# A change to a kernel

A Trainium2 kernel in Tile for eight cores. Each change is traced through the code before it is run; then its result is given, and at the end why.

## The inputs

From the reference program:

~~~python
D_MODEL = 1024
BATCH = 1
SEQ = 512
DEPTH = 2
N_META = 16
D_CONV = D_MODEL
CONV_WIDTH = 31
D_RWKV = D_MODEL
HEAD_SIZE = 64
N_RWKV_HEADS = D_RWKV // HEAD_SIZE
RANK_W = 64
RANK_A = 64
RANK_G = 128
D_FF = 2816
LN_EPS = 1e-5
GN_EPS = 64e-5
ALPHA = (2 * DEPTH) ** 0.25
BETA = (8 * DEPTH) ** -0.25
RWKV_COLS = 3 * D_RWKV + RANK_W + RANK_A + RANK_G
N_IN = 2 * D_CONV + RWKV_COLS + 2 * D_MODEL
kernel_name = "hybrid_conformer_rwkv7_macaron_deepnorm"
_drawn_inputs = setup_float32
def setup_float32(seed: int = 0) -> dict:
    key = jax.random.key(0)
    ks = iter(jax.random.split(key, 40))
    nrm = lambda shape, s: jax.random.normal(next(ks), shape, jnp.float32) * s
    gain = lambda shape: 1.0 + nrm(shape, 0.02)
    D, F, Ld = D_MODEL, D_FF, DEPTH
    return {
        "x": nrm((BATCH, SEQ, D), 1.0),
        "meta_tokens": nrm((N_META, D), 1.0),
        "ln1_g": gain((Ld, D)), "ln1_b": nrm((Ld, D), 0.02),
        "ffn1_wg": nrm((Ld, D, F), D ** -0.5),
        "ffn1_wu": nrm((Ld, D, F), D ** -0.5),
        "ffn1_wd": nrm((Ld, F, D), F ** -0.5 * BETA),
        "w_in": nrm((Ld, D, N_IN), D ** -0.5),
        "time_mix": jax.random.uniform(next(ks), (Ld, RWKV_COLS), jnp.float32),
        "conv_w": nrm((Ld, CONV_WIDTH, D_CONV), CONV_WIDTH ** -0.5),
        "conv_b": nrm((Ld, D_CONV), 0.02),
        "conv_ln_g": gain((Ld, D_CONV)), "conv_ln_b": nrm((Ld, D_CONV), 0.02),
        "conv_wo": nrm((Ld, D_CONV, D), D_CONV ** -0.5),
        "w0": jax.random.uniform(next(ks), (Ld, D_RWKV), jnp.float32, -6.0, 1.0),
        "w_up": nrm((Ld, RANK_W, D_RWKV), 0.5 * RANK_W ** -0.5),
        "a0": nrm((Ld, D_RWKV), 0.1),
        "a_up": nrm((Ld, RANK_A, D_RWKV), RANK_A ** -0.5),
        "g_up": nrm((Ld, RANK_G, D_RWKV), RANK_G ** -0.5),
        "k_k": 0.85 + nrm((Ld, D_RWKV), 0.02),
        "k_a": gain((Ld, D_RWKV)),
        "r_k": nrm((Ld, N_RWKV_HEADS, HEAD_SIZE), 0.1),
        "lnx_g": gain((Ld, D_RWKV)), "lnx_b": nrm((Ld, D_RWKV), 0.02),
        "rwkv_wo": nrm((Ld, D_RWKV, D), D_RWKV ** -0.5),
        "w_out": nrm((Ld, D, D), D ** -0.5 * BETA),
        "ln2_g": gain((Ld, D)), "ln2_b": nrm((Ld, D), 0.02),
        "ffn2_wg": nrm((Ld, D, F), D ** -0.5),
        "ffn2_wu": nrm((Ld, D, F), D ** -0.5),
        "ffn2_wd": nrm((Ld, F, D), F ** -0.5 * BETA),
        "ln3_g": gain((Ld, D)), "ln3_b": nrm((Ld, D), 0.02),
    }
def setup_float32(seed=0):
    import zlib
    import numpy as np
    out = dict(_drawn_inputs(seed))
    spreads = {}
    factors = {'conv_b': 8.0,
     'conv_ln_g': 8.0,
     'conv_ln_b': 8.0,
     'w_up': 8.0,
     'a0': 8.0,
     'k_k': 8.0,
     'k_a': 8.0,
     'lnx_g': 8.0,
     'lnx_b': 8.0}
    for name, (base, spread) in spreads.items():
        noise = np.random.default_rng([zlib.crc32(name.encode()), seed]).standard_normal(out[name].shape)
        drawn = base * np.exp(spread * noise) if base else spread * noise
        out[name] = __import__('jax').numpy.asarray(drawn.astype(out[name].dtype))
    for name, factor in factors.items():
        out[name] = (out[name] * factor).astype(out[name].dtype)
    return out
def setup_inputs():
    return {k: jnp.asarray(v).astype(jnp.bfloat16) for k, v in setup_float32(0).items()}
~~~

## The kernel

This version passes the check below. Parts that the changes do not touch are left out, as marked.

~~~python
import math
import ml_dtypes
import numpy as np
import concourse.bass as bass
from concourse import mybir
AF = mybir.ActivationFunctionType
ALU = mybir.AluOpType
BF = mybir.dt.bfloat16
F32 = mybir.dt.float32
I32 = mybir.dt.int32
G8 = [list(range(8))]
AX = ("core_a", "core_b", "hbm")
P = 128
D = 1024
KT = 8
FS = 352
NTOK = 528
META = 16
C = 88
PIECES = [(0, 264), (264, 264)]
ALPHA = 4.0 ** 0.25
LN_EPS = 1e-5
# ... lines 23 to 28 stand in the diff
    s = {}
    for f in ("ffn1", "ffn2"):
# ... lines 31 to 39 left out
def _consts():
    cols = []
    off = {}
    def add(name, a):
        b = np.zeros((P, a.shape[1]), np.float32)
        b[: a.shape[0]] = a
        off[name] = (sum(x.shape[1] for x in cols), a.shape[1])
        cols.append(b)
    eye = np.eye(P)
    bd = np.kron(np.eye(2), np.ones((64, 64)))
    add("ident", eye)
    add("ones", np.full((P, P), 1.0 / D))
# ... lines 52 to 65 left out
    r = np.ones((P, max(t for _, t in PIECES)))
# ... lines 67 to 69 left out
def kernel(tc, ins, outs):
    nc = tc.nc
    V, S, T_, GP, SY = nc.vector, nc.scalar, nc.tensor, nc.gpsimd, nc.sync
# ... lines 73 to 75 left out
    from contextlib import ExitStack
    with ExitStack() as es:
        cp = es.enter_context(tc.sbuf_pool(name="cst", bufs=1))
# ... lines 79 to 81 left out
        def sb(shape, dt, tag, bufs=2):
            return sp.tile(shape, dt, name=tag, tag=tag, bufs=NBUF.get(tag, bufs))
        def big(rows, cols):
            return sp.tile([P, 2112], BF, name="big", tag="big", bufs=4)[:rows, :cols]
# ... lines 86 to 99 stand in the diff
        cst = cp.tile([P, NCST], BF, name="cst")
        xin = wp.tile([P, 4, D], BF, name="xin", tag="o_w_out", bufs=1)
        xme = cp.tile([META, D], BF, name="xme")
        vrA = cp.tile([P, P], BF, name="vrA")
        vrB = cp.tile([32, P], BF, name="vrB")
        vrC = cp.tile([62, P], BF, name="vrC")
        def K(name, rows=P):
            o, w = coff[name]
            return cst[:rows, o : o + w]
        def dma(out, in_, eng=None, after=None):
            i = (eng or SY).dma_start(out=out, in_=in_)
            if after is not None:
                tc.add_manual_dep(
                    i.ins, after.name,
                    mybir.DependencyInfo(mybir.DependencyClass.Sync, mybir.DependencyReason.DATA),
                    reason="throttle",
                )
            return i
        dma(xme[:], ins["meta_tokens"][:, :])
        for j in range(4):
            dma(xin[:, j, :], ins["x"][0, j * P : (j + 1) * P, :])
            if j == 0:
                dma(cst[:], cdram[:, :])
        def later(key, out, in_):
            pend.append((key, lambda after: dma(out, in_, after=after)))
        def load_ffn(l, f):
            key = "ffn%d%s" % (l, f)
            alt = (l, f) == (1, "ffn1")
            gu = wp.tile([P, 2, KT, FS], BF, name="gu", tag="o_conv_wo" if alt else "gu", bufs=1)
            wg, wu = gu[:, 0], gu[:, 1]
            wd = wp.tile([P, 3, D], BF, name="wd", tag="o_rwkv_wo" if alt else "wd", bufs=1)
            for hf in range(2):
                for w, nm in ((wg, "_wg"), (wu, "_wu")):
                    k0 = 4 * hf
                    later(key, w[:, k0 : k0 + 4], ins[f + nm][l, k0 * P : (k0 + 4) * P].rearrange("(k p) f -> p k f", p=P))
            later(key, wd[:, 0:2, :], ins[f + "_wd"][l, 0:256].rearrange("(k p) f -> p k f", p=P))
            later(key, wd[:96, 2, :], ins[f + "_wd"][l, 256:352])
            ffnw[l, 0 if f == "ffn1" else 1] = (wg, wu, wd, key)
        SEC = [3072, 2048, 4096, 0, 1024, 5376, 6400]
        def load_mix(l):
            key = "mix%d" % l
            wi = wp.tile([P, 7, KT, P], BF, name="wi", tag="wi", bufs=1)
            wl = wp.tile([P, KT, 256], BF, name="wl", tag="wl", bufs=1)
            wup = wp.tile([P, P], BF, name="wup", tag="wup", bufs=1)
            gup = wp.tile([P, P], BF, name="gup", tag="gup", bufs=1)
            later(key, wl[:], ins["w_in"][l, :, 5120:5376].rearrange("(k p) f -> p k f", p=P))
            later(key, wup[0:64, :], ins["w_up"][l])
            later(key, wup[64:128, :], ins["a_up"][l])
            later(key, gup[:], ins["g_up"][l])
            for s, o in enumerate(SEC):
                later(key, wi[:, s], ins["w_in"][l, :, bass.ds(spid * P + o, P)].rearrange("(k p) f -> p k f", p=P))
            mixw[l] = (wi, wl, wup, gup, key)
        def load_out(l):
            key = "out%d" % l
            r = []
            for nm in ("conv_wo", "rwkv_wo", "w_out"):
                w = wp.tile([P, KT, D], BF, name="o_" + nm, tag="o_" + nm, bufs=1)
                v = ins[nm][l].rearrange("(k p) f -> p k f", p=P)
                for q in range(4):
                    later(key, w[:, 2 * q : 2 * q + 2, :], v[:, 2 * q : 2 * q + 2, :])
                r.append(w)
            outw[l] = (*r, key)
# ... lines 162 to 164 left out
        load_ffn(0, "ffn1")
        flush("ffn0ffn1")
        V.memset(vrB[:], 0.0)
        for j, nm in enumerate(("ln1_g", "ln1_b", "ln2_g", "ln2_b", "ln3_g", "ln3_b", "conv_ln_g", "conv_ln_b")):
            dma(vrA[16 * j : 16 * j + 16, :], ins[nm][:, :].rearrange("l (a b) -> (l a) b", b=P), GP)
        for j, nm in enumerate(("w0", "a0", "k_k", "k_a", "r_k", "lnx_g", "lnx_b", "conv_b")):
            src = ins[nm][:, :, :].rearrange("l h n -> l (h n)") if nm == "r_k" else ins[nm][:, :]
            dma(vrB[2 * j : 2 * j + 2, :], src, GP)
        for l in range(2):
            v = ins["time_mix"][l, 0:3072].rearrange("(s d) -> s d", d=D)
            dma(vrB[16 + 3 * l : 19 + 3 * l, :], v[:, bass.ds(gpid * P, P)], GP)
        dma(vrB[22:26, :], ins["time_mix"][:, 3072:3328].rearrange("l (a b) -> l a b", b=P), GP)
        dma(vrC[:], ins["conv_w"][:, :, :].rearrange("l t c -> (l t) c"), GP)
        load_mix(0)
        flush("mix0")
        h0T = wp.tile([P, KT, NTOK], BF, name="h0T", tag="o_rwkv_wo", bufs=1)
        def tr_in(src, rows, col):
            pt = ps(BF)
            for k in range(KT):
                T_.transpose(pt[:, k * P : k * P + rows], src[:rows, k * P : (k + 1) * P], K("ident")[:rows, :rows])
            v = pt[:].rearrange("p (k t) -> p k t", k=KT)[:, :, :rows]
            return v, h0T[:, :, col : col + rows]
        v, o = tr_in(xme, META, 0)
        V.tensor_copy(o, v)
        for j in range(4):
            v, o = tr_in(xin[:, j, :], P, META + j * P)
            if j % 2 == 0:
                V.tensor_copy(o, v)
            else:
                S.copy(o, v)
        vA = cp.tile([P, P], F32, name="vA")
        vB = cp.tile([P, 32], F32, name="vB")
        vC = cp.tile([P, 2, 4, 8], BF, name="vC")
        vD = cp.tile([P, 32], F32, name="vD")
        wcv = [cp.tile([P, 32, 32], BF, name="wcv%d" % l) for l in range(2)]
        def vecA(v, l):
            return vA[:, v * 16 + l * 8 : v * 16 + l * 8 + 8]
        NB = {n: j for j, n in enumerate(("w0", "a0", "k_k", "k_a", "r_k", "lnx_g", "lnx_b", "conv_b"))}
# ... lines 203 to 205 left out
        def vectors():
            pt = ps(BF)
            T_.transpose(pt[:, 0:P], vrA[:], K("ident"))
            V.tensor_copy(vA[:], pt[:, 0:P])
            pt = ps(BF)
            T_.transpose(pt[:, 0:32], vrB[:], K("ident")[:32, :32])
            V.tensor_copy(vB[:], pt[:, 0:32])
            V.tensor_scalar(vD[:, 0:4], vB[:, 0:4], scalar1=0.5, scalar2=None, op0=ALU.mult)
            V.tensor_scalar(vD[:, 4:6], vB[:, 6:8], scalar1=0.5, scalar2=None, op0=ALU.mult)
            V.tensor_scalar(vD[:, 6:8], vB[:, 6:8], scalar1=-0.5, scalar2=1.0, op0=ALU.mult, op1=ALU.add)
            V.tensor_scalar(vD[:, 16:26], vB[:, 16:26], scalar1=-1.0, scalar2=1.0, op0=ALU.mult, op1=ALU.add)
            pt = ps(BF)
            T_.transpose(pt[:, 0:62], vrC[:], K("ident")[:62, :62])
            cw = cp.tile([P, 2, 32], BF, name="cw")
            V.memset(cw[:], 0.0)
            V.tensor_scalar(cw[:, :, 0:31], pt[:, 0:62].rearrange("p (l t) -> p l t", l=2), scalar1=0.5, scalar2=None, op0=ALU.mult)
            for j in range(4):
                for g in range(4):
                    GP.tensor_copy(
                        vC[32 * j : 32 * j + 32, :, g, :],
                        cw[32 * g : 32 * g + 32, :, :].rearrange("p l (q j) -> p l q j", j=4)[:, :, :, j],
                    )
            for l in range(2):
                GP.tensor_tensor(
                    wcv[l][:],
                    K("eye4").unsqueeze(1).broadcast_to([P, 32, 32]),
                    vC[:, l].rearrange("p g q -> p (g q)").unsqueeze(2).broadcast_to([P, 32, 32]),
                    op=ALU.mult,
                )
        def rn(ap, n):
            return ap.rearrange("p (r n) -> p r n", n=n)
        def exchange(pi, out, in_, **kw):
            with tc.collective(replica_groups=G8, shared_outs=[out], sems=1, stream="p%d" % pi) as cc:
# ... lines 239 to 244 stand in the diff
            y = sb([P, N], F32, tag + "y", 3)[:rows]
            V.tensor_scalar(y.bitcast(I32), x.bitcast(I32), scalar1=-0.5, scalar2=1597463007.0, op0=ALU.mult, op1=ALU.add)
# ... lines 247 to 252 left out
        hs = [None] * len(PIECES)
        def norm(x, xb, n, l, gi, bi, out):
            mp = ps()
            for k in range(KT):
                T_.matmul(mp[:, :n], lhsT=K("ones"), rhs=xb[:, k, :], start=k == 0, stop=k == KT - 1)
            xc = sb([P, KT, n], F32, "xc")
# ... lines 259 to 271 stand in the diff
            wg, wu, wd, key = ffnw[l, f]
            flush(key)
            ff = []
            for m, (c0, M) in enumerate(MT):
# ... lines 276 to 281 stand in the diff
                S.activation(th[:M], g[:M, :T], AF.Tanh, scale=0.5)
                V.scalar_tensor_tensor(th[:M], th[:M], 1.0, g[:M, :T], op0=ALU.add, op1=ALU.mult)
# ... lines 284 to 290 stand in the diff
                for m, (c0, M) in enumerate(MT):
                    T_.matmul(y[:, :T], lhsT=wd[:M, m, o * P : (o + 1) * P], rhs=ff[m][:M], start=m == 0, stop=m == 2)
                if o % 2 == 0:
# ... lines 294 to 301 stand in the diff
            n = T // 8
# ... lines 303 to 309 stand in the diff
            x = sb([P, KT, n], F32, "lx")
            smv = sm[:, :T].rearrange("p (k n) -> p k n", n=n)
            V.scalar_tensor_tensor(x[:], smv, scale, hs[pi][:], op0=ALU.mult, op1=ALU.add)
            xb = sb([P, KT, n], BF, "b")
# ... lines 314 to 320 stand in the diff
            GP.tensor_scalar(h[:], hb[:, 0:KT, :], scalar1=ALPHA, scalar2=0.0, op0=ALU.mult, op1=ALU.add)
            hs[pi] = h
            if lowrank:
                wl = mixw[l][1]
                lp = ps()
                for i in range(2):
                    for k in range(KT):
# ... lines 328 to 334 stand in the diff
        state = {}
        def mix_in(pi, l, hT):
            t0, T = PIECES[pi]
            n = T // 8
            nch = T // C
            wi, wl, wup, gup, key = mixw[l]
            flush(key)
            def proj(s):
                z = ps()
                for k in range(KT):
                    T_.matmul(z[:, :T], lhsT=wi[:, s, k, :], rhs=hT[:, :, k, :], start=k == 0, stop=k == KT - 1)
                return z
            def tmix(key, src, col, dt, out=None):
                zt = zprev.pop((l, key), None)
                if zt is None:
                    zt = sb([P, 1 + T], BF, "zt%s" % key, 2)
# ... lines 351 to 353 left out
                if len(src.shape) == 3:
                    S.activation(rn(zt[:, 1:], n), src, AF.Identity, scale=tm)
                else:
                    S.activation(zt[:, 1:], src, AF.Identity, scale=tm)
                if pi + 1 < len(PIECES):
                    zn = sb([P, 1 + PIECES[pi + 1][1]], BF, "zt%s" % key, 2)
                    S.copy(zn[:, 0:1], zt[:, T : T + 1])
                    zprev[l, key] = zn
                o = sb([P, T], dt, "f" if dt == F32 else "b")
                if len(src.shape) == 3:
                    V.scalar_tensor_tensor(rn(o[:], n), src, ot, rn(zt[:, 0:T], n), op0=ALU.mult, op1=ALU.add)
# ... lines 365 to 367 left out
            za = tmix("lw", hT[:, :, KT, :], 22 + 2 * l, BF)
            zg = tmix("lg", hT[:, :, KT + 1, :], 23 + 2 * l, BF)
# ... lines 370 to 381 stand in the diff
            cs = sb([P, T], F32, "f")
            V.tensor_tensor_scan(cs[:], K("rst")[:, :T], ld[:], 0.0, op0=ALU.mult, op1=ALU.add)
# ... lines 384 to 386 left out
            S.activation(ec[:, :, 1:], cs3, AF.Exp)
            ei = sb([P, nch, C], F32, "f")
            S.activation(ei[:], cs3, AF.Exp, scale=-1.0)
            ta = sb([P, T], F32, "f")
# ... lines 391 to 412 stand in the diff
            inv = sb([C, nch, 2], F32, "inv")
            V.tensor_scalar(inv[:], n2[:C, : 2 * nch].rearrange("p (c h) -> p c h", h=2), scalar1=1e-24, scalar2=None, op0=ALU.max)
            V.reciprocal(inv[:], inv[:])
            minv = sb([C, 2, nch, C], BF, "minv", 2)
            for h in range(2):
                V.tensor_tensor(
                    minv[:, h],
                    K("msu", C).unsqueeze(1).broadcast_to([C, nch, C]),
                    inv[:, :, h].unsqueeze(2).broadcast_to([C, nch, C]),
                    op=ALU.mult,
# ... lines 423 to 428 stand in the diff
            V.scalar_tensor_tensor(at[:], c3(kh), -1.0, ec[:, :, 0:C], op0=ALU.mult, op1=ALU.mult)
# ... lines 430 to 435 stand in the diff
            V.tensor_tensor(rt[:], c3(rm), ec[:, :, 1:], op=ALU.mult)
            ecC = ec[:, :, C : C + 1].broadcast_to([P, nch, C])
            bh = sb([P, nch, C], BF, "b")
# ... lines 439 to 450 stand in the diff
            for c in range(nch):
                pt = ps(BF)
                for q, srct in enumerate((at[:, c, :], vm[:, c * C : (c + 1) * C], bh[:, c, :], kh2[:, c, :])):
# ... lines 454 to 459 stand in the diff
                for h in range(2):
                    a = ps()
                    hp = slice(64 * h, 64 * h + 64)
# ... lines 463 to 476 stand in the diff
            for b in LEVELS:
                last = b == LEVELS[-1]
                z = sb([C, 2, nch, C], BF, "tz")
                for h in range(2):
                    a = ps()
# ... lines 482 to 487 stand in the diff
                        if tt is None:
                            GP.tensor_tensor(t2[:, h], z[:, h], Ib, op=ALU.add)
                        else:
                            a = ps()
                            for c in range(nch):
                                cc_ = slice(c * C, (c + 1) * C)
                                T_.matmul(a[:C, cc_], lhsT=I, rhs=tt[:, h, c, :], start=True, stop=False)
                                T_.matmul(a[:C, cc_], lhsT=ttT[:, h, c, :], rhs=z[:, h, c, :], start=False, stop=True)
                            S.copy(t2[:, h], a[:C, :T].rearrange("p (c t) -> p c t", t=C))
                t2T = sb([C, 2, nch, C], BF, "ttT")
                for h in range(2):
                    a = ps()
# ... lines 500 to 514 stand in the diff
                for h in range(2):
                    T_.matmul(a[:C, h * 128 : (h + 1) * 128], lhsT=ttT[:, h, c, :], rhs=rhs_t[:, c, h, :], start=True, stop=True)
                V.tensor_tensor(
                    wu_[:, c].rearrange("p w h d -> p h w d"),
# ... lines 519 to 524 stand in the diff
            Uc = lambda c: wu_[:, c, 1].rearrange("p h d -> p (h d)")
# ... lines 526 to 530 left out
            bdb = K("bdm").unsqueeze(1).broadcast_to([P, nch, P])
            mt = sb([P, nch, P], BF, "mt", 2)
# ... lines 533 to 538 stand in the diff
                for h in range(2):
# ... lines 540 to 543 left out
            rpt = sb([P, nch, C], BF, "b")
# ... lines 545 to 550 stand in the diff
                st = sb([P, P], BF, "st", 5)
                V.memset(st[:], 0.0)
            for c in range(nch):
# ... lines 554 to 557 left out
                V.scalar_tensor_tensor(tcn[:], st[:], ec[:, c, C : C + 1], qs[:, c, :], op0=ALU.mult, op1=ALU.add)
# ... lines 559 to 579 stand in the diff
            V.tensor_tensor(ycs[:], rb[:, :T], ycs[:], op=ALU.mult)
            V.tensor_scalar(ycs[:], ycs[:], scalar1=vecB("lnx_g", l), scalar2=vecB("lnx_b", l), op0=ALU.mult, op1=ALU.add)
            V.tensor_tensor(ycs[:], ycs[:], bv[:], op=ALU.add)
# ... lines 583 to 589 stand in the diff
            n = T // 8
            wi = mixw[l][0]
            def proj(s):
                z = ps()
                for k in range(KT):
                    T_.matmul(z[:, :T], lhsT=wi[:, s, k, :], rhs=hT[:, :, k, :], start=k == 0, stop=k == KT - 1)
# ... lines 596 to 601 stand in the diff
                ub = sb([P, T + 32], BF, "ub")
                V.memset(ub[:], 0.0)
            th = sb([P, T], F32, "f")
            S.activation(th[:], zb[:, :T], AF.Tanh, scale=0.5)
            V.scalar_tensor_tensor(ub[:, 30 : 30 + T], th[:], 1.0, za[:, :T], op0=ALU.add, op1=ALU.mult)
            if pi + 1 < len(PIECES):
                un = sb([P, PIECES[pi + 1][1] + 32], BF, "ub")
# ... lines 609 to 629 stand in the diff
            for o in range(KT):
# ... lines 631 to 633 left out
        def mix_own(pi, l, rc):
            t0, T = PIECES[pi]
            n = T // 8
            flush(outw[l][3])
# ... lines 638 to 648 stand in the diff
            return h1
        def mix_out(pi, l, rc, yr, h1):
            t0, T = PIECES[pi]
            n = T // 8
            _, rwo, wout, _ = outw[l]
            y2 = outproj(rwo, yr, n)
            h2 = sb([P, KT, n], F32, "f")
# ... lines 656 to 716 stand in the diff
~~~

## The check

Each version is built for the chip and then run in the instruction-level simulator with its race detector on. The run must end, and the outputs must be finite and agree with the reference within bounds. A version can fail by a data race, a semaphore race, a deadlock, NaN or inf, wrong values, a read of memory that it has not written, or a refusal by the build. The simulator fills memory that was never written with NaN and refuses most reads of bytes that still belong to an earlier tile. Tile gives a tile its slot at its first write; tiles of one tag take their slots in the order in which the code first writes them, while other ready work may be reordered; a deadlock over slots is found when the kernel is built. The race detector takes semaphore waits and drains, with what follows from them, as order. Queue order serves between TensorE's matmuls and transposes, except in the row-tile case below; on another engine it does not order a compute instruction's write after an earlier compute instruction's read, whatever the distance. It also counts as data races, when nothing orders them, two engines on one PSUM bank and 32-partition quadrant, reads included; two matmuls from different row tiles of one tiling mode into one bank and quadrant; and two Pool instructions in which different Q7 cores both read or both write the same 16 partitions, the cores being counted from each operand's start partition. A wait on an engine's compute instruction covers its earlier compute instructions. Most reads of SBUF or PSUM bytes last written under another tensor's name are refused, padding included.

## Change 1, to the kernel above

~~~diff
--- before.py
+++ after.py
@@ -23,6 +23,7 @@
 GN_EPS = 64e-5
 MT = [(0, 128), (128, 128), (256, 96)]
 NBUF = {"f": 19, "b": 26}
+PUMP_US = 2.0
 LEVELS = [1, 2, 4, 8, 16, 32, 64]
 LDK = -0.5 * math.exp(-0.5)
 def input_shard_spec():
@@ -86,14 +87,84 @@
         def ps(dt=F32):
             return pp.tile([P, 512 if dt == F32 else 1024], dt, name="ps", tag="ps", bufs=8)
         pend = []
+        def last_pe():
+            pe = [i for i in nc.all_instructions() if "Mat" in type(i).__name__]
+            return pe[-1] if pe else None
         def pump(k=1):
             for _ in range(k):
                 if pend:
-                    pe = [i for i in nc.all_instructions() if "Mat" in type(i).__name__]
-                    pend.pop(0)[1](pe[-1] if pe else None)
+                    pend.pop(0)[1](last_pe())
         def flush(key):
             while any(q[0] == key for q in pend):
                 pump()
+        class Interleave:
+            def __init__(self):
+                self.th = []
+                self.ev = {}
+                self.eng = {}
+                self.seen = 0
+                self.next_pump = 0.0
+            def add(self, gen, ready=0.0):
+                self.th.append([ready, len(self.th), gen, None])
+            def cost(self):
+                ins_ = list(nc.all_instructions())
+                new, self.seen = ins_[self.seen :], len(ins_)
+                c = {}
+                for i in new:
+                    e = i.engine
+                    if not len(i.outs) or "DMA" in type(i).__name__:
+                        continue
+                    try:
+                        n = math.prod(q[1] for q in list(i.outs[0].ap)[1:])
+                    except Exception:
+                        continue
+                    if e == mybir.EngineType.PE:
+                        t = max(0.028, n * 0.00052)
+                    elif e == mybir.EngineType.DVE:
+                        t = 0.07 + n * 0.00104
+                    elif e == mybir.EngineType.Activation:
+                        t = 0.1 + n * 0.0008
+                    else:
+                        t = 0.1 + n * 0.002
+                    c[e] = c.get(e, 0) + t
+                return c
+            def run(self):
+                E = mybir.EngineType
+                self.cost()
+                while self.th:
+                    live = [t for t in self.th if t[3] is None or t[3] in self.ev]
+                    for t in live:
+                        if t[3] is not None:
+                            t[0] = max(t[0], self.ev[t[3]])
+                            t[3] = None
+                    t = min(live, key=lambda t: (t[0], t[1]))
+                    self.now = t
+                    try:
+                        y = next(t[2])
+                    except StopIteration:
+                        y = None
+                        self.th.remove(t)
+                    c = self.cost()
+                    e = t[0]
+                    if E.PE in c:
+                        e = max(e, self.eng.get(E.PE, 0)) + c.pop(E.PE)
+                        self.eng[E.PE] = e
+                    end = e
+                    for g, w in c.items():
+                        x = max(e, self.eng.get(g, 0)) + w
+                        self.eng[g] = x
+                        end = max(end, x)
+                    t[0] = end + 0.25
+                    if isinstance(y, tuple):
+                        t[3] = y
+                    elif y is not None:
+                        t[0] += y
+                    while pend and self.next_pump < e:
+                        pump()
+                        self.next_pump = max(self.next_pump + PUMP_US, e - 3 * PUMP_US)
+            def post(self, key):
+                self.ev[key] = self.now[0]
+        IL = Interleave()
         spid = SY.partition_id()
         gpid = GP.partition_id()
         vpid = V.partition_id()
@@ -239,6 +310,7 @@
                 (r,) = cc.sems
                 inc = cc.remote_dma_broadcast_einops(out, in_, remote_sem=r, **kw)
                 cc.wait_inc(r, inc, acquire=[out])
+            yield 2.2
         def rsqrt(v, rows, N, eps, tag):
             x = sb([P, N], F32, tag + "x")[:rows]
             V.tensor_scalar(x, v, scalar1=eps, scalar2=None, op0=ALU.add)
@@ -259,13 +331,16 @@
             V.tensor_tensor(xc[:], x, mp[:, :n].unsqueeze(1).broadcast_to([P, KT, n]), op=ALU.subtract)
             sq = sb([P, KT, n], BF, "b")
             S.activation(sq[:], xc[:], AF.Square)
+            yield
             vp = ps()
             for k in range(KT):
                 T_.matmul(vp[:, :n], lhsT=K("ones"), rhs=sq[:, k, :], start=k == 0, stop=k == KT - 1)
             rs = rsqrt(vp[:, :n], P, n, LN_EPS, "ln")
+            yield 1.0
             V.tensor_tensor(xc[:], xc[:], rs.unsqueeze(1).broadcast_to([P, KT, n]), op=ALU.mult)
             V.tensor_tensor(xc[:], xc[:], vecA(gi, l).unsqueeze(2).broadcast_to([P, KT, n]), op=ALU.mult)
             V.tensor_tensor(out, xc[:], vecA(bi, l).unsqueeze(2).broadcast_to([P, KT, n]), op=ALU.add)
+            yield 0.3
         def ffn(pi, l, f, rhs):
             t0, T = PIECES[pi]
             n = T // 8
@@ -276,6 +351,7 @@
                 g, u = ps(), ps()
                 for k in range(KT):
                     T_.matmul(g[:M, :T], lhsT=wg[:, k, c0 : c0 + M], rhs=rhs(k), start=k == 0, stop=k == KT - 1)
+                yield -0.25
                 for k in range(KT):
                     T_.matmul(u[:M, :T], lhsT=wu[:, k, c0 : c0 + M], rhs=rhs(k), start=k == 0, stop=k == KT - 1)
                 th = sb([P, T], F32, "fth", 2)
@@ -284,7 +360,7 @@
                 fm = sb([P, T], BF, "ff%d" % m)
                 V.tensor_tensor(fm[:M], th[:M], u[:M, :T], op=ALU.mult)
                 ff.append(fm)
-                pump()
+                yield
             snd = big(P, 8 * KT * n).rearrange("p (r k n) -> p r k n", r=8, k=KT)
             for o in range(KT):
                 y = ps()
@@ -294,8 +370,9 @@
                     S.copy(snd[:, :, o, :], rn(y[:, :T], n))
                 else:
                     V.tensor_copy(snd[:, :, o, :], rn(y[:, :T], n))
+                yield -0.6
             rcv = big(P, 8 * KT * n).rearrange("p (r f) -> p r f", r=8)
-            exchange(pi, rcv, snd.rearrange("p r k n -> p r (k n)"), rearrange="R p S f -> S p R f")
+            yield from exchange(pi, rcv, snd.rearrange("p r k n -> p r (k n)"), rearrange="R p S f -> S p R f")
             return rcv
         def ffn_norm(pi, l, f, rcv, gi, bi, lowrank=False, final=False):
             t0, T = PIECES[pi]
@@ -303,7 +380,7 @@
             sm = ps()
             for r in range(8):
                 T_.matmul(sm[:, :T], lhsT=K("ident"), rhs=rcv[:, r, :], start=r == 0, stop=r == 7)
-            return resid_norm(pi, l, sm, 0.25, gi, bi, lowrank, final)
+            return (yield from resid_norm(pi, l, sm, 0.25, gi, bi, lowrank, final))
         def resid_norm(pi, l, sm, scale, gi, bi, lowrank=False, final=False):
             t0, T = PIECES[pi]
             n = T // 8
@@ -314,7 +391,8 @@
             S.copy(xb[:], x[:])
             W = KT + 2 if lowrank else KT
             hb = sb([P, W, n], BF, "hb")
-            norm(x[:], xb, n, l, gi, bi, hb[:, 0:KT, :])
+            yield
+            yield from norm(x[:], xb, n, l, gi, bi, hb[:, 0:KT, :])
             if final:
                 return hb
             h = sb([P, KT, n], F32, "hs", 3)
@@ -328,7 +406,7 @@
                         T_.matmul(lp[:, i * n : (i + 1) * n], lhsT=wl[:, k, i * P : (i + 1) * P], rhs=hb[:, k, :], start=k == 0, stop=k == KT - 1)
                 S.copy(hb[:, KT:, :], lp[:, : 2 * n].rearrange("p (k n) -> p k n", n=n))
             hT = sb([P, 8, W, n], BF, "hT")
-            exchange(pi, hT[:].rearrange("p r k n -> p r (k n)"), hb[:].rearrange("p k n -> p (k n)"), repeat="R p f -> S p R f")
+            yield from exchange(pi, hT[:].rearrange("p r k n -> p r (k n)"), hb[:].rearrange("p k n -> p (k n)"), repeat="R p f -> S p R f")
             return hT
         zprev = {}
         uprev = {}
@@ -370,12 +448,14 @@
             S.activation(za[0:64], za[0:64], AF.Tanh)
             S.activation(zg[:], zg[:], AF.Tanh, scale=0.5)
             V.tensor_scalar(zg[:], zg[:], scalar1=1.0, scalar2=None, op0=ALU.add)
+            yield
             xw = ps()
             T_.matmul(xw[:, :T], lhsT=wup[0:64, :], rhs=za[0:64, :], start=True, stop=True)
             xa = ps()
             T_.matmul(xa[:, :T], lhsT=wup[64:128, :], rhs=za[64:128, :], start=True, stop=True)
             gt = ps()
             T_.matmul(gt[:, :T], lhsT=gup[:], rhs=zg[:], start=True, stop=True)
+            yield
             ld = sb([P, T], F32, "f")
             S.activation(ld[:], xw[:, :T], AF.Tanh, scale=0.5, bias=vD[:, 0 + l : 1 + l])
             V.tensor_scalar(ld[:], ld[:], scalar1=LDK, scalar2=LDK, op0=ALU.mult, op1=ALU.add)
@@ -391,22 +471,24 @@
             S.activation(ta[:], xa[:, :T], AF.Tanh, scale=0.5, bias=vD[:, 2 + l : 3 + l])
             gs = sb([P, T], BF, "b")
             S.activation(gs[:], gt[:, :T], AF.Copy, scale=0.5)
-            pump()
+            yield
             zk = proj(0)
-            pump()
             km = tmix("k", zk[:, :T], 16 + 3 * l + 1, F32)
+            yield -0.5
             zr = proj(1)
-            pump()
             rm = tmix("r", zr[:, :T], 16 + 3 * l + 0, F32)
+            yield -0.5
             zv = proj(2)
-            pump()
             vm = tmix("v", zv[:, :T], 16 + 3 * l + 2, BF)
+            IL.post(("z", pi, l))
+            yield
             def c3(t):
                 return t[:].rearrange("p (c t) -> p c t", t=C)
             kh = sb([P, T], F32, "f")
             V.tensor_scalar(kh[:], km[:], scalar1=vecB("k_k", l), scalar2=None, op0=ALU.mult)
             sqk = sb([P, T], BF, "b")
             S.activation(sqk[:], kh[:], AF.Square)
+            yield
             n2 = ps()
             for c in range(nch):
                 T_.matmul(n2[:C, 2 * c : 2 * c + 2], lhsT=sqk[:, c * C : (c + 1) * C], rhs=K("hind"), start=True, stop=True)
@@ -423,6 +505,7 @@
                 )
             ab = sb([P, T], F32, "f")
             V.scalar_tensor_tensor(ab[:], ta[:], 1.0, kh[:], op0=ALU.add, op1=ALU.mult)
+            yield
             bt = sb([P, nch, C], BF, "b")
             V.scalar_tensor_tensor(bt[:], c3(ab), 0.5, ei[:], op0=ALU.mult, op1=ALU.mult)
             at = sb([P, nch, C], BF, "b")
@@ -430,6 +513,7 @@
             k2 = sb([P, T], F32, "f")
             V.tensor_scalar(k2[:], ta[:], scalar1=vD[:, 4 + l : 5 + l], scalar2=vD[:, 6 + l : 7 + l], op0=ALU.mult, op1=ALU.add)
             V.tensor_tensor(k2[:], k2[:], km[:], op=ALU.mult)
+            yield
             kt = sb([P, nch, C], BF, "b")
             V.tensor_tensor(kt[:], c3(k2), ei[:], op=ALU.mult)
             rt = sb([P, nch, C], BF, "b")
@@ -439,12 +523,14 @@
             V.tensor_tensor(bh[:], bt[:], ecC, op=ALU.mult)
             kh2 = sb([P, nch, C], BF, "b")
             V.tensor_tensor(kh2[:], kt[:], ecC, op=ALU.mult)
+            yield
             bo = sb([P, T], BF, "b")
             V.scalar_tensor_tensor(bo[:], rm[:], vecB("r_k", l), k2[:], op0=ALU.mult, op1=ALU.mult)
             bp = ps()
             T_.matmul(bp[:, :T], lhsT=K("bdm"), rhs=bo[:], start=True, stop=True)
             bv = sb([P, T], F32, "f")
             V.tensor_tensor(bv[:], bp[:, :T], vm[:], op=ALU.mult)
+            yield -0.3
             bg = big(C, nch * 640)
             rhs_t = bg[:, : nch * 256].rearrange("p (c h d) -> p c h d", h=2, d=128)
             tok = bg[:, nch * 256 :].rearrange("p (c q d) -> p c q d", q=3, d=P)
@@ -454,6 +540,7 @@
                     T_.transpose(pt[:C, q * P : (q + 1) * P], srct, K("ident"))
                 S.copy(tok[:, c], pt[:C, P : 4 * P].rearrange("p (q d) -> p q d", d=P))
                 V.tensor_copy(rhs_t[:, c, :, 0:64], pt[:C, 0:P].rearrange("p (h d) -> p h d", d=64))
+            yield -0.8
             prods = big(C, 4 * 2 * T).rearrange("p (x h c t) -> p x h c t", x=4, h=2, t=C)
             def prod(lhs, rhs, mask, x):
                 o = prods[:, x]
@@ -463,14 +550,17 @@
                     for c in range(nch):
                         T_.matmul(a[:C, c * C : (c + 1) * C], lhsT=lhs[hp, c, :], rhs=rhs[hp, c, :], start=True, stop=True)
                     V.tensor_tensor(o[:, h], a[:C, :T].rearrange("p (c t) -> p c t", t=C), mask(h), op=ALU.mult)
-                pump()
                 return o
             def bmask(nm):
                 return lambda h: K(nm, C).unsqueeze(1).broadcast_to([C, nch, C])
             nt = prod(bt, at, lambda h: minv[:, h], 0)
+            yield -0.8
             akt = prod(kt, at, bmask("msu"), 1)
+            yield -0.8
             art = prod(bt, rt, bmask("miu"), 2)
+            yield -0.8
             arkt = prod(kt, rt, bmask("miu"), 3)
+            yield
             I = K("ident", C)[:, :C]
             Ib = I.unsqueeze(1).broadcast_to([C, nch, C])
             tt = ttT = None
@@ -482,6 +572,7 @@
                     for c in range(nch):
                         T_.matmul(a[:C, c * C : (c + 1) * C], lhsT=nt[:, h, c, :], rhs=I if tt is None else tt[:, h, c, :], start=True, stop=True)
                     V.tensor_tensor(z[:, h], a[:C, :T].rearrange("p (c t) -> p c t", t=C), bmask("m%d" % b)(h), op=ALU.mult)
+                yield
                 if not last:
                     t2 = sb([C, 2, nch, C], BF, "tt")
                     for h in range(2):
@@ -500,15 +591,16 @@
                     for c in range(nch):
                         T_.matmul(a[:C, c * C : (c + 1) * C], lhsT=z[:, h, c, :], rhs=I if ttT is None else ttT[:, h, c, :], start=True, stop=True)
                     V.tensor_tensor(t2T[:, h], a[:C, :T].rearrange("p (c t) -> p c t", t=C), Ib if ttT is None else ttT[:, h], op=ALU.add)
-                pump()
                 if not last:
                     tt = t2
                 ttT = t2T
+                yield
             a = ps()
             for c in range(nch):
                 for h in range(2):
                     T_.matmul(a[:C, (2 * c + h) * 64 : (2 * c + h + 1) * 64], lhsT=akt[:, h, c, :], rhs=tok[:, c, 0, 64 * h : 64 * h + 64], start=True, stop=True)
             S.copy(rhs_t[:, :, :, 64:128], a[:C, : nch * 128].rearrange("p (c h d) -> p c h d", h=2, d=64))
+            yield
             wu_ = sb([C, nch, 2, 2, 64], BF, "wu_", 2)
             for c in range(nch):
                 a = ps()
@@ -519,6 +611,7 @@
                     a[:C, 0:256].rearrange("p (h w d) -> p h w d", h=2, w=2),
                     inv[:, c, :].unsqueeze(2).unsqueeze(3).broadcast_to([C, 2, 2, 64]), op=ALU.mult,
                 )
+            yield
             mq = ps()
             qq = ps()
             Wc = lambda c: wu_[:, c, 0].rearrange("p h d -> p (h d)")
@@ -533,6 +626,7 @@
             V.tensor_tensor(mt[:], mq[:, : nch * P].rearrange("p (c d) -> p c d", d=P), bdb, op=ALU.mult)
             qs = sb([P, nch, P], F32, "qs", 2)
             V.tensor_tensor(qs[:], qq[:, : nch * P].rearrange("p (c d) -> p c d", d=P), bdb, op=ALU.mult)
+            yield -0.8
             rp = ps()
             y0 = ps()
             for c in range(nch):
@@ -545,6 +639,9 @@
             V.tensor_tensor(rpt[:], rp[:, :T].rearrange("p (c t) -> p c t", t=C), rt[:], op=ALU.add)
             y0s = sb([P, T], F32, "f")
             S.copy(y0s[:], y0[:, :T])
+            yield
+            if pi > 0:
+                yield ("state", pi - 1, l)
             yp = ps()
             st = state.get(l)
             if st is None:
@@ -559,21 +656,27 @@
                 s2 = sb([P, P], BF, "st", 5)
                 V.tensor_tensor(s2[:], mp[:, :P], tcn[:], op=ALU.add)
                 st = s2
+                yield
             state[l] = st
+            IL.post(("state", pi, l))
             yb = sb([P, T], BF, "b")
             V.tensor_tensor(yb[:], yp[:, :T], y0s[:], op=ALU.add)
+            yield
             yc = ps()
             T_.matmul(yc[:, :T], lhsT=K("cmat"), rhs=yb[:], start=True, stop=True)
             sqy = sb([P, T], BF, "b")
             S.activation(sqy[:], yc[:, :T], AF.Square)
             ycs = sb([P, T], F32, "f")
             S.copy(ycs[:], yc[:, :T])
+            yield
             vy = ps()
             for c in range(nch):
                 T_.matmul(vy[:C, 2 * c : 2 * c + 2], lhsT=sqy[:, c * C : (c + 1) * C], rhs=K("hind64"), start=True, stop=True)
             rs = rsqrt(vy[:C, : 2 * nch], C, 2 * nch, GN_EPS, "gn")
+            yield 1.0
             rse = sb([C, 2 * nch, 64], BF, "rse")
             V.tensor_copy(rse[:], rs.unsqueeze(2).broadcast_to([C, 2 * nch, 64]))
+            yield
             rb = ps(BF)
             for c in range(nch):
                 T_.transpose(rb[:, c * C : (c + 1) * C], rse[:, 2 * c : 2 * c + 2, :].rearrange("p h d -> p (h d)"), K("ident", C)[:, :C])
@@ -583,7 +686,7 @@
             ysn = sb([P, T], BF, "b")
             V.tensor_tensor(ysn[:], ycs[:], gs[:], op=ALU.mult)
             yr = sb([P, 8, n], BF, "yrcv")
-            exchange(pi, yr[:], rn(ysn[:], n), rearrange="R p S f -> S p R f")
+            yield from exchange(pi, yr[:], rn(ysn[:], n), rearrange="R p S f -> S p R f")
             return yr
         def mix_conv(pi, l, hT):
             t0, T = PIECES[pi]
@@ -596,6 +699,7 @@
                 return z
             snd = sb([P, 8, 3, n], BF, "cs_snd", 2)
             za = proj(3)
+            yield -0.25
             zb = proj(4)
             ub = uprev.pop(l, None)
             if ub is None:
@@ -609,21 +713,24 @@
                 V.memset(un[:, 30:], 0.0)
                 V.tensor_copy(un[:, 0:30], ub[:, T : T + 30])
                 uprev[l] = un
+                IL.post(("u", pi, l))
             ug = sb([P, 4, T + 28], BF, "ug", 1)
             for g in range(4):
                 for j in range(4):
                     o_, i_ = ug[32 * j : 32 * j + 32, g, :], ub[32 * g : 32 * g + 32, j : j + T + 28]
                     (S.copy if (g * 4 + j) % 3 == 2 else GP.tensor_copy)(o_, i_)
+            yield
             cv = ps()
             for q in range(8):
                 for g in range(4):
                     T_.matmul(cv[32 * g : 32 * g + 32, :T], lhsT=wcv[l][:, g * 8 + q, :], rhs=ug[:, g, 4 * q : 4 * q + T], start=q == 0, stop=q == 7)
             S.activation(snd[:, :, 0, :], rn(cv[:, :T], n), AF.Identity, bias=vecB("conv_b", l))
             for j in range(2):
+                yield
                 z = proj(5 + j)
                 S.activation(snd[:, :, 1 + j, :], rn(z[:, :T], n), AF.Tanh, scale=0.5)
             rc = sb([P, 8, 3, n], BF, "cs_rcv")
-            exchange(pi, rc[:].rearrange("p r k n -> p r (k n)"), snd[:].rearrange("p r k n -> p r (k n)"), rearrange="R p S f -> S p R f")
+            yield from exchange(pi, rc[:].rearrange("p r k n -> p r (k n)"), snd[:].rearrange("p r k n -> p r (k n)"), rearrange="R p S f -> S p R f")
             return rc
         def outproj(w, rhs, n):
             y = ps()
@@ -638,11 +745,12 @@
             cwo = outw[l][0]
             pre = sb([P, KT, n], F32, "f")
             u = rc[:, :, 0, :]
-            norm(u, u, n, l, 6, 7, pre[:])
+            yield from norm(u, u, n, l, 6, 7, pre[:])
             th = sb([P, KT, n], F32, "f")
             S.activation(th[:], pre[:], AF.Tanh, scale=0.5)
             us = sb([P, KT, n], BF, "b")
             V.scalar_tensor_tensor(us[:], th[:], 1.0, pre[:], op0=ALU.add, op1=ALU.mult)
+            yield
             yc = outproj(cwo, us, n)
             h1 = sb([P, KT, n], F32, "f")
             V.scalar_tensor_tensor(h1[:], rc[:, :, 1, :], 1.0, yc[:, :T].rearrange("p (k n) -> p k n", n=n), op0=ALU.add, op1=ALU.mult)
@@ -656,61 +764,66 @@
             V.scalar_tensor_tensor(h2[:], rc[:, :, 2, :], 1.0, y2[:, :T].rearrange("p (k n) -> p k n", n=n), op0=ALU.add, op1=ALU.mult)
             hm = sb([P, KT, n], BF, "b")
             V.scalar_tensor_tensor(hm[:], h1[:], 0.5, h2[:], op0=ALU.mult, op1=ALU.add)
+            yield
             m = outproj(wout, hm, n)
-            return resid_norm(pi, l, m, 0.5, 2, 3)
+            return (yield from resid_norm(pi, l, m, 0.5, 2, 3))
         np_ = len(PIECES)
-        hT = [None] * np_
-        first = [None]
         for pi, (t0, T) in enumerate(PIECES):
             n = T // 8
             h = sb([P, KT, n], F32, "hs", 3)
             V.tensor_scalar(h[:], h0T[:, :, bass.ds(vpid * n + t0, n)], scalar1=ALPHA, scalar2=None, op0=ALU.mult)
             hs[pi] = h
-        R = range(np_)
-        for l in range(2):
-            rcv = [None] * np_
-            for pi in R:
-                t0, T = PIECES[pi]
+        def conv_thread(pi, l, hT, box):
+            if pi > 0:
+                yield ("u", pi - 1, l)
+            rc = yield from mix_conv(pi, l, hT)
+            h1 = yield from mix_own(pi, l, rc)
+            box.append((rc, h1))
+            IL.post(("conv", pi, l))
+        def main(pi):
+            t0, T = PIECES[pi]
+            n = T // 8
+            lead = pi == 0
+            hT = None
+            for l in range(2):
                 if l == 0:
-                    rhs = lambda k, t0=t0, T=T: h0T[:, k, t0 : t0 + T]
+                    rhs = lambda k: h0T[:, k, t0 : t0 + T]
                 else:
-                    rhs = lambda k, h=hT[pi]: h[:, :, k, :]
-                rcv[pi] = ffn(pi, l, 0, rhs)
-            if l == 0:
-                vectors()
-            load_out(l)
-            hx = [None] * np_
-            for pi in R:
-                hx[pi] = ffn_norm(pi, l, 0, rcv[pi], 0, 1, lowrank=True)
-            load_ffn(l, "ffn2")
-            yr = [None] * np_
-            rc = [None] * np_
-            h1 = [None] * np_
-            for pi in R:
-                yr[pi] = mix_in(pi, l, hx[pi])
-                rc[pi] = mix_conv(pi, l, hx[pi])
-                h1[pi] = mix_own(pi, l, rc[pi])
-            if l == 0:
-                load_ffn(1, "ffn1")
-                load_mix(1)
-            for pi in R:
-                hT[pi] = mix_out(pi, l, rc[pi], yr[pi], h1[pi])
-            for pi in R:
-                rcv[pi] = ffn(pi, l, 1, lambda k, h=hT[pi]: h[:, :, k, :])
-            for pi in R:
-                hT[pi] = ffn_norm(pi, l, 1, rcv[pi], 4, 5, final=l == 1)
-        for pi, (t0, T) in enumerate(PIECES):
-            n = T // 8
+                    rhs = lambda k, h=hT: h[:, :, k, :]
+                rcv = yield from ffn(pi, l, 0, rhs)
+                if lead:
+                    if l == 0:
+                        vectors()
+                    load_out(l)
+                    load_ffn(l, "ffn2")
+                hx = yield from ffn_norm(pi, l, 0, rcv, 0, 1, lowrank=True)
+                box = []
+                IL.add(conv_thread(pi, l, hx, box), IL.now[0] + 1.0)
+                if pi > 0:
+                    yield ("z", pi - 1, l)
+                yr = yield from mix_in(pi, l, hx)
+                yield ("conv", pi, l)
+                rc, h1 = box[0]
+                if lead and l == 0:
+                    load_ffn(1, "ffn1")
+                    load_mix(1)
+                hT = yield from mix_out(pi, l, rc, yr, h1)
+                rcv = yield from ffn(pi, l, 1, lambda k, h=hT: h[:, :, k, :])
+                hT = yield from ffn_norm(pi, l, 1, rcv, 4, 5, final=l == 1)
             pt = ps(BF)
             for k in range(KT):
-                T_.transpose(pt[:n, k * P : (k + 1) * P], hT[pi][:, k, :], K("ident"))
+                T_.transpose(pt[:n, k * P : (k + 1) * P], hT[:, k, :], K("ident"))
             to = big(n, D)
             S.copy(to, pt[:n, :])
             al = wp.tile([n, 8, D], BF, name="al%d" % pi, tag="o_conv_wo" if pi % 2 else "o_rwkv_wo", bufs=1)
-            exchange(pi, al[:], to, repeat="R p f -> S p R f")
+            yield from exchange(pi, al[:], to, repeat="R p f -> S p R f")
             o = outs[0][0]
             if t0 == 0:
                 dma(o[0 : n - META, :], al[META:n, 0, :])
                 dma(o[n - META : T - META, :].rearrange("(r p) d -> p r d", p=n), al[:, 1:8, :])
             else:
                 dma(o[t0 - META : t0 - META + T, :].rearrange("(r p) d -> p r d", p=n), al[:, :, :])
+        for pi in range(np_):
+            IL.add(main(pi))
+        with tc.manual_schedule(engines={mybir.EngineType.PE, mybir.EngineType.DVE, mybir.EngineType.Activation, mybir.EngineType.SP}):
+            IL.run()
~~~

### Trace

1. Hunks in order.
- `PUMP_US` is a new constant. `NBUF = {"f": 19, "b": 26}` stays as it was.
- `Interleave` runs generators by modelled time. It pumps weight loads on time and holds events in `ev`.
- `exchange`, `norm`, `ffn`, `ffn_norm`, `resid_norm`, `mix_in`, `mix_conv`, `mix_own` and `mix_out` become generators. They touch tags `f`, `b`, `big`, `xc`, `hT`, `ff*`, `ub`, `tz`, `tt`, `ttT`, `wu_` and PSUM tag `ps`.
- Events are posted: `("z",pi,l)`, `("u",pi,l)`, `("state",pi,l)`, `("conv",pi,l)`.
- The driver becomes `main(0)`, `main(1)` and one `conv_thread` per piece and layer, under `manual_schedule` for PE, DVE, Activation and SP.

2. Generator plumbing. Is any converted function still called plainly? All five `exchange` calls carry `yield from`, and so do `norm`, `resid_norm` and the driver's calls. `vectors`, `outproj`, `proj` and `prod` hold no yield and are called plainly. This closes.

3. Events. Can `live` become empty? `main(1)` waits on `("z", 0, l)`, posted after `vm`. `conv_thread(1)` waits on `("u", 0, l)`, posted inside `if pi + 1 < len(PIECES)`, which holds for pi 0. The state wait is `("state", 0, l)`, posted after `state[l] = st`. `("conv", pi, l)` is posted at each conv thread's end. No Python-level wait lacks a poster. The carries `zprev` and `uprev` are filled before those posts, so piece 1 finds them.

4. PSUM, 8 slots of tag `ps`. What stays live over a yield? In `ffn`, `g` crosses `yield -0.25` (1 per main). In `mix_in`, `xw`, `xa`, `gt` cross one yield (3), and later `yp` crosses the chunk loop (1). In `mix_conv`, `za` crosses one (1). The z event keeps `main(1)` out of its three until `main(0)` is past its own. The worst case is about 3 + 1 + 1 + 1, plus two in use by the running step, so 8 suffices.

5. Two-slot tags that hold one tile per piece. `hT`: `hx` dies at the last `proj`, and the next `hT` comes after `yield ("conv", pi, l)`, so it is one per main. `xc`: `main(pi)` waits for conv before `mix_out`, so a piece is in one `norm` at a time. `ff0..2`, `cs_snd`, `cs_rcv`, `yrcv`, `minv`, `inv`, `wu_`, `mt` and `qs` are also one per piece. `big` is `snd`+`rcv` or `bg`+`prods`, two per main and four in all. These close on the default `bufs=2` and on `bufs=4`.

6. Weights. `load_ffn(1, "ffn1")` puts `wd` into tag `o_rwkv_wo`, bufs 1, while `main(1)` still has to run `outproj(rwo, yr, n)`. With pumping by time that DMA can be emitted first, and SP then waits for a later read. Whether an exchange is issued from SP behind it stays open.

7. The doubling loop needs more than one tile per piece. Its tiles are `sb([C, 2, nch, C], BF, ...)` with tags `tz`, `tt`, `ttT`. None is in `NBUF`, so `def sb(shape, dt, tag, bufs=2)` gives two slots each. Take them in turn.
- `tz`: z is written, crosses one yield, and its last readers are the matmuls of the next step. One per main fits two slots.
- `tt`: at level b the readers of the old `tt` are PE matmuls, those for `z` and those with `lhsT=I, rhs=tt[:, h, c, :]`. PE need not wait for `S.copy(t2[:, h], ...)` to finish them, since each h has its own `ps` tile. So the old slot can free before the new tile's first write. One per main can do.
- `ttT`: the question is whether the same holds.

8. The line is `V.tensor_tensor(t2T[:, h], a..., Ib if ttT is None else ttT[:, h], op=ALU.add)`, for h = 0 and 1. The h = 0 instruction makes the first write of `t2T` and itself reads the old `ttT`. The h = 1 instruction, next on DVE, reads `ttT[:, 1]`. So the old `ttT` cannot be released before the new `t2T` has a slot. Each step from level 2 on needs two live `ttT` tiles for one piece. The unchanged order ran the pieces one after the other, and two were enough.

9. By hand with both pieces in the loop. `main(0)` at the end of level 4 holds T0; T0 crosses `yield`, as `ttT = t2T` keeps it for the next level. `main(1)` runs level 1: `ttT is None`, its `t2T` takes the second slot, T1, and crosses its `yield`. `main(0)` at level 8 asks for a third tile at h = 0. T0 is held by that same instruction and the next; T1 is held until `main(1)`'s level 2 add. That add writes another `ttT` tile, which comes after `main(0)`'s tile in first-write order and after it on the DVE queue. Neither slot can ever free. The same cycle closes if `main(1)` is the one to ask, while `main(0)` keeps its last `ttT` for `lhsT=ttT[:, h, c, :]` in the `wu_` step.

10. Do the two loops overlap in emitted order? Both mains start at 0 and take turns in `ffn`, so `main(1)` is likely at the z wait when `main(0)` posts z. Its lag is then roughly the pre-z part of `mix_in`. By the cost model the two `tmix` and tanh steps are about 2 us, the low-rank steps about 3, and three projections at 8 × 0.137 = 1.1 us of PE plus Activation and DVE work are about 1.5 each. That is near 10 us, some more with conv on PE.
One level: the z step has PE 6 × 0.046 = 0.27 and DVE 2 × 0.345 = 0.69, plus 0.25, so 1.2. The second step has PE about 0.8, DVE 0.69, plus 0.25, so 1.7. Seven levels give about 20 us, longer when both pieces share DVE. From z to the loop both pieces run the same steps, so the lag stays below the loop length.
The middle trip then has `main(0)` near level 8 while `main(1)` is at level 1, the state of step 9. The last trip is 64, after which `ttT` lives on through two more steps, which widens the window.

11. Could reordering save it? DVE is among the engines of `manual_schedule`, so its order is as emitted. Even without that, `main(1)`'s releasing add is itself the first write of a later `ttT` tile. The cycle follows from the printed `bufs`.

12. Remaining places, briefly. `f` at 19 and `b` at 26: a main peaks at about 8 and 9, its conv thread at about 3 and 2, so they fit. `ub` at 2 would need `main(0)` a whole layer ahead, which the lag does not give. No new PSUM sharing between engines appears.

13. Weighing. The `ttT` cycle comes with any overlap of the two doubling loops, and the modelled lag of about 10 us against a loop of about 20 us makes overlap nearly sure. It stops scheduling before any value could be computed. The weight slot of step 6 is only possible and is of the same kind. The forecast is a slot deadlock, found when the kernel is built. The doubt left is the estimated lag.

Verdict before the run: it deadlocks (chance of passing: 10 in 100).

### Result

The version deadlocked.

~~~text
concourse.bass_interp.DeadlockException: Deadlock detected!
Tile ttT_1603 (needed by I-1608, InstTensorTensor from kernel.py::593) is waiting for a slot of tag 'ttT' (without tag= or offset=, a tile's tag is its name) of pool 'act' (bufs=2); all of that tag's slots are held by ttT_1539, ttT_1553.
Tile ps_1665 (needed by I-1666, InstMatmult from kernel.py::585) is waiting for a slot of tag 'ps' (without tag= or offset=, a tile's tag is its name) of pool 'psm' (bufs=8); all of that tag's slots are held by ps_1604, ps_1609, ps_1632, ps_1637, ps_1643, ps_1648, ps_1654, ps_1659.
If the tiles on a line above must be live at the same time, raise bufs= for their tag or give some of them another tag.
Core 0, ins I-1613, InstTensorTensor from kernel.py::593 deadlocked waiting for instruction I-1608, InstTensorTensor from kernel.py::593 to start in instruction I-1613
Core 0, ins I-1636, InstTensorTensor from kernel.py::593 deadlocked waiting for instruction I-1613, InstTensorTensor from kernel.py::593 to start in instruction I-1636
Core 0, ins I-1647, InstTensorTensor from kernel.py::574 deadlocked waiting for instruction I-1641, InstTensorTensor from kernel.py::593 to start in instruction I-1647
Core 0, ins I-1652, InstTensorTensor from kernel.py::574 deadlocked waiting for instruction I-1647, InstTensorTensor from kernel.py::574 to start in instruction I-1652
Core 0, ins I-1658, InstTensorTensor from kernel.py::574 deadlocked waiting for instruction I-1647, InstTensorTensor from kernel.py::574 to start in instruction I-1658
Core 0, ins I-1663, InstTensorTensor from kernels/tile_own_c5
~~~

## Trying a fix

Steps 8 and 9 found this. The message's `ttT_1603`, wanted by I-1608 at line 593, is the third tile; `ttT_1539` and `ttT_1553` hold both slots. The eight full `ps` slots follow from the stopped adds. A repair can supply one spare `ttT` slot; the message is cut at its end.

~~~diff
--- before.py
+++ after.py
@@ -23,5 +23,5 @@
 GN_EPS = 64e-5
 MT = [(0, 128), (128, 128), (256, 96)]
-NBUF = {"f": 19, "b": 26}
+NBUF = {"f": 19, "b": 26, "ttT": 3}
 PUMP_US = 2.0
 LEVELS = [1, 2, 4, 8, 16, 32, 64]
~~~

Each piece keeps one `ttT` tile over a yield, and both adds of a step are emitted without a yield between them, so one spare slot serves the pieces in turn. `tz` and `tt` release through PE reads and keep two. The third slot costs 2 * 3 * 88 * 2 = 1056 bytes per partition, in a space that looks fairly full. Faults hidden so far, such as the weight slots of step 6 or the single `ug`, weigh more. Chance of passing: 66 in 100.

The patched version passed the check.

The run confirms that three `ttT` slots suffice for the check; the patched version was not run on a chip. It cures the fault, adds no ordering and keeps the overlap, at 1056 bytes per partition. One wording is off. "`tz` and `tt` release through PE reads" misses the level 1 `GP.tensor_tensor(t2[:, h], z[:, h], Ib, op=ALU.add)`.

## Why change 1 failed

Tiles of one tag take their slots in the order of their first writes, and a slot is held until its tile's last access, read or write. The order comes from the check's text, and the message shows both slots held. The add in the loop writes a new `ttT` tile while it reads the old one, so a step needs a spare slot beyond what each piece keeps over `yield`. Before the change `mix_in` ran to its end for one piece before the next, so the default `bufs=2` served.

On a chip. The build stops while the instructions are being ordered, so no program exists and nothing reaches a chip.

The trace in hindsight. Steps 8 and 9 decided it and hold: two pieces keep one tile each and the asking add needs a third. The two adds of a step have no `yield` between them, so the spare passes from piece to piece.

Step 7 is false in a detail: for `tz`, "its last readers are the matmuls of the next step". At level 1 `GP.tensor_tensor(t2[:, h], z[:, h], Ib, op=ALU.add)` reads z as well. Two slots for `tz` still passed.

Step 9's last sentence goes too far. In the `wu_` step the last `ttT` is read only by matmuls that write PSUM and need no `ttT` slot, so the `ttT` slots alone do not close a cycle there. It closes only if those matmuls are stuck behind work that waits on the blocked add.

Step 12's figures do not show that `f` fits: 2 × (8 + 3) = 22 tiles against 19. The patched version passes with 19, so those peaks do not stop the build.

Step 10's lag rests on estimates; the blocked `ttT` add bears out the overlap, while the level named in step 9 is illustrative. Step 11's emitted DVE order is a reading of `manual_schedule` that no run tested alone.

Step 6 stayed open. The patched version keeps that load order and passes, which settles the doubt for the check.

To carry over. When a change interleaves pieces that used to run one after the other, count for each slot tag the tiles that every piece keeps over a yield. Add a spare where the instruction that first writes the new tile, or one ordered after it, still reads the old one: one if each step first writes only one tile of the tag and runs without a yield, possibly more if a step writes several or can be split. Compare the sum with `bufs`.
